# Two-layer trunk of token mixers and gated FFNs, split-precision matmuls

A Trainium2 kernel in raw Bass, and a series of changes to it. Each change is traced through the code, then its result is given.

The kernel keeps 256 tokens of width 2048 in `xn` as two halves of 128 rows and streams weight slots through the four-place ring `raw`. For each slot the scalar engine copies `raw` to `hi` and raises `hi_ready`, the vector engine writes the remainder to `lo` and raises `lo_ready`, and the tensor engine multiplies with both and raises `slot_used`. At the start the tensor engine transposes the norm vectors through `aux` into `vecs` and the chunks of `xn` through `start_bank`, and `h_hi_of` and `h_lo` turn those chunks into the scaled pair held in `act`. The value, query and key products, the stick-breaking attention, the gated recurrence, the pooling and the FFN layers then share the PSUM tensors `main` and `aux`. Every engine runs its own program, and only counted semaphores order one engine against another.

## The inputs

The reference program's inputs, by name, type and shape:

~~~text
x: float32 [1, 256, 2048]
mix_norm: float32 [2, 2048]
ffn_norm: float32 [2, 2048]
final_norm: float32 [2048]
ab_w_in: float32 [1, 2048, 7168]
lb_logits: float32 [2, 1024]
hg_out_norm: float32 [1, 128]
ab_w_out: float32 [1, 2048, 2048]
pool_w: float32 [1, 4, 512, 512]
pool_scale: float32 [1, 2048]
ffn_w_gate: float32 [2, 2048, 5632]
ffn_w_up: float32 [2, 2048, 5632]
ffn_w_down: float32 [2, 5632, 2048]
~~~

## The kernel

This version passes the check below. Parts that the changes do not touch are left out, as marked.

~~~python
from contextlib import ExitStack, contextmanager
import concourse.bass as bass
from concourse import mybir
F32 = mybir.dt.float32
F32R = mybir.dt.float32r
U32 = mybir.dt.uint32
ALU = mybir.AluOpType
ACT = mybir.ActivationFunctionType
AX = mybir.AxisListType
P = 128
TOKENS = 256
D = 2048
DT = D // P
FFN = 5632
HEADS = 8
PAIRS = HEADS // 2
EPS = 1e-6
RING = 4
COLS = 256
DEPTH = 8
SLOT = DEPTH * COLS
QA, FA, IA, GA, QB, KB, VB = (1024 * n for n in range(7))
UNITS = (4, 4, 3)
WIDE = 512
WINDOWS = (2, 4, 8, 16)
GROUPS = len(WINDOWS)
SPILL = 16
HG_LINKS = 30
LEVELS = 7
S_V, J_V = (0, 12), (0, 5)
S_QK, J_QK = (4, 8, 16, 20), (1, 3, 6, 8)
HG_SLOTS, HG_JOBS = 8, 4
S_HG, J_HG = 24, 10
X_HG = 2 * PAIRS
S_OUTB, J_OUTB = S_HG + HG_SLOTS * PAIRS, J_HG + HG_JOBS * PAIRS
S_OUTA, J_OUTA = S_OUTB + 8, J_OUTB + 4
UNIT_ALL = sum(UNITS)
FFN_SLOTS = 8 * UNIT_ALL + 4 * UNIT_ALL
FFN_JOBS = 2 * UNIT_ALL + 4 * len(UNITS)
S_FFN0, J_FFN0 = S_OUTA + 8, J_OUTA + 4
S_POOL, J_POOL = S_FFN0 + FFN_SLOTS, J_FFN0 + FFN_JOBS
S_FFN1, J_FFN1 = S_POOL + GROUPS, J_POOL + GROUPS
SLOTS, JOBS = S_FFN1 + FFN_SLOTS, J_FFN1 + FFN_JOBS
T_OUT, T_H0 = 0, 4
T_POOL = T_H0 + UNIT_ALL
T_MIX = T_POOL + 4
T_H1 = T_MIX + 4
T_HIDDEN = (T_H0, T_H1)
N_MIX0, N_FFN0, N_MIX1, N_FFN1, N_FINAL = range(5)
V_MIX, V_FFN, V_LB, V_HGN, V_ALL = 0, 32, 64, 80, 81
def ffn_groups(s0, j0):
    out, u = [], 0
    for n in UNITS:
        out.append((s0, j0, u, n))
        s0, j0, u = s0 + 12 * n, j0 + 2 * n + 4, u + n
    return out
class Count:
    def __init__(self, base, stride=0, i=0):
        self.base, self.stride, self.i = base, stride, i
    def __add__(self, k):
        return Count(self.base + k, self.stride, self.i)
    def times(self, k):
        return Count(self.base * k, self.stride * k, self.i)
    def lap(self):
        return Count(self.base // RING, self.stride // RING, self.i)
    @property
    def place(self):
        assert self.stride % RING == 0
        return self.base % RING
    @property
    def parity(self):
        assert self.stride % 2 == 0
        return self.base % 2
    @property
    def value(self):
        return self.base + self.i * self.stride if self.stride else self.base
def need(eng, semaphore, count):
    v = count.value if isinstance(count, Count) else count
    if not (isinstance(v, int) and v <= 0):
        eng.wait_ge(semaphore, v)
class Chain:
    def __init__(self, eng, sem):
        self.eng, self.sem, self.base, self.n, self.used = eng, sem, 0, 0, 0
    def link(self, ins):
        ins.then_inc(self.sem, 1)
        self.n += 1
    def settle(self):
        self.eng.wait_ge(self.sem, self.base + self.n)
# ... lines 89 to 96 left out
def one(tile):
    v = tile.value if isinstance(tile, Count) else tile
    return slice(v, v + 1) if isinstance(v, int) else bass.ds(v, 1)
def both(tile):
    v = tile.value
    return slice(v, v + 2) if isinstance(v, int) else bass.ds(v, 2)
def tiles_of(p):
    return both(p.times(2))
def trunk(nc, x, mix_norm, ffn_norm, final_norm, ab_w_in, lb_logits, hg_out_norm, ab_w_out,
          pool_w, pool_scale, w_gate, w_up, w_down, out):
    with ExitStack() as ctx:
        def sb(name, shape, dt=F32):
            return ctx.enter_context(nc.sbuf_tensor(name, shape, dt))
        def sem(name):
            return ctx.enter_context(nc.semaphore(name))
        def semaphores(name, n):
            return [sem(f"{name}{i}") for i in range(n)]
# ... lines 114 to 135 left out
        def pair(a):
            return work[:, a:a + 512].rearrange("p (c t) -> p c t", c=2)
# ... lines 138 to 157 left out
        window = work[:, 2048:3584].rearrange("p (g t) -> p g t", g=GROUPS)
        across = work[:, 3584:5632]
        squares = cross[:].rearrange("p c t -> p (c t)")
        main = ctx.enter_context(nc.psum_tensor("main", [P, 4, 512], F32))
        aux = ctx.enter_context(nc.psum_tensor("aux", [P, 4, 512], F32))
        def start_bank(n):
            return (main if n < 4 else aux)[:, n % 4, :].rearrange("p (c t) -> p c t", c=2)
        def bank(job):
            return main[:, 2 * job.parity:2 * job.parity + 2, :]
        x_loaded, raw_loaded = semaphores("x_loaded", 4), semaphores("raw_loaded", RING)
        out_scaled = semaphores("out_scaled", 4)
        ident_made = sem("ident_made")
        ones_made = sem("ones_made")
        pads_made = sem("pads_made")
        hi_ready = sem("hi_ready")
        cross_ready = sem("cross_ready")
        row_sq = sem("row_sq")
        row_rms = sem("row_rms")
        vec_T = sem("vec_T")
        vecs_ready = sem("vecs_ready")
        lb_diff = sem("lb_diff")
        lb_ready = sem("lb_ready")
        h_hi = sem("h_hi")
        wt_ready = sem("wt_ready")
        sb_hi = sem("sb_hi")
# ... lines 183 to 191 left out
        job_emptied = sem("job_emptied")
        row_rstd = sem("row_rstd")
        diag_ready = sem("diag_ready")
        rstd_bc = sem("rstd_bc")
# ... lines 196 to 239 left out
        def _(sp):
            x_rows = x[0].rearrange("(h p) d -> p h d", p=P)
            def load_x(c):
                sp.dma_start(xn[:, :, WIDE * c:WIDE * (c + 1)], x_rows[:, :, WIDE * c:WIDE * (c + 1)]
                             ).then_inc(x_loaded[c], 16)
            def load(s, src, depth):
                need(sp, lo_ready, s + (1 - RING))
                size = depth * src.shape[-1]
                dst = raw[:, s.place, 0:size].rearrange("p (k c) -> p k c", k=depth)
                sp.dma_start(dst, src).then_inc(raw_loaded[s.place], 16)
            def block_rows(w, row, depth, col):
                return w[row:row + depth * P, bass.ds(col, COLS)].rearrange("(k p) c -> p k c", p=P)
            def wide_rows(w, row, col, depth=4):
                return w[row:row + depth * P, col:col + WIDE].rearrange("(k p) c -> p k c", p=P)
            def first_half(a):
                return raw[:, 0, 1024 * a:1024 * (a + 1)].rearrange("p (k c) -> p k c", k=2)
            sp.dma_start(vrows[V_MIX:V_MIX + 32, :], mix_norm.rearrange("l (t p) -> (l t) p", p=P)
                         ).then_inc(mix_loaded, 16)
            load_x(0)
            sp.dma_start(first_half(0), wide_rows(ab_w_in[0], 0, VB, 2)).then_inc(raw_first, 16)
# ... lines 260 to 298 left out
                                 wide_rows(w_down[layer], WIDE * (u0 + i), WIDE * m), 4)
                    if layer == 1 and u0 == 0:
                        sp.wait_ge(job_emptied, J_POOL + GROUPS)
                        sp.dma_start(across, final_norm.partition_broadcast(P)).then_inc(final_loaded, 16)
            for h in range(2):
                for n, (a, b) in enumerate(((0, 3 * WIDE), (3 * WIDE, D))):
                    sp.wait_ge(out_scaled[2 * h + n], 1)
                    sp.dma_start(out[0, h * P:(h + 1) * P, a:b], xn[:, h, a:b]).then_inc(out_stored, 16)
            sp.wait_ge(out_stored, 4 * 16)
        @block.gpsimd
        def _(pool):
            chain = Chain(pool, pool_chain)
            nc.gpsimd.memset(ones[:], 1.0).then_inc(ones_made, 1)
            chain.link(nc.gpsimd.memset(ident[:], 0.0))
            chain.link(nc.gpsimd.memset(tri[:], 1.0))
            chain.link(nc.gpsimd.memset(lmask[:], 1.0))
            chain.link(nc.gpsimd.memset(eps[:], EPS))
            chain.settle()
            nc.gpsimd.affine_select(out=ident[:], in_=ident[:], compare_op=ALU.not_equal, fill=1.0, base=0,
                                    pattern=[[-1, P]], channel_multiplier=1).then_inc(ident_made, 1)
            chain.link(nc.gpsimd.affine_select(out=tri[:, 0, :], in_=tri[:, 0, :], compare_op=ALU.is_gt, fill=0.0,
                                               base=0, pattern=[[-1, P]], channel_multiplier=1))
            chain.link(nc.gpsimd.affine_select(out=tri[:, 1, :], in_=tri[:, 1, :], compare_op=ALU.is_ge, fill=0.0,
                                               base=0, pattern=[[1, P]], channel_multiplier=-1))
            for lv in range(LEVELS):
                h = 1 << lv
                m = lmask[:, lv, :].rearrange("p (n j) -> p n j", j=h)
                chain.link(nc.gpsimd.affine_select(out=m, in_=m, compare_op=ALU.is_ge, fill=0.0, base=0,
                                                   pattern=[[-2 * h, 64 // h], [0, h]], channel_multiplier=1))
            chain.settle()
            for lv in range(LEVELS):
                h = 1 << lv
                m = lmask[:, lv, :].rearrange("p (n j) -> p n j", j=h)
                chain.link(nc.gpsimd.affine_select(out=m, in_=m, compare_op=ALU.is_ge, fill=0.0, base=h - 1,
                                                   pattern=[[2 * h, 64 // h], [0, h]], channel_multiplier=-1))
            chain.link(nc.gpsimd.memset(sg, 0.0))
            chain.link(nc.gpsimd.memset(kp, 0.0))
            chain.link(nc.gpsimd.memset(reset, 0.0))
            chain.settle()
            chain.link(nc.gpsimd.memset(reset2[:, :, P:P + 1], 1.0))
            nc.gpsimd.memset(reset2[:, :, W2 - 1:W2], 1.0).then_inc(pads_made, 1)
            pool.wait_ge(hg_out, PAIRS)
            for g, w in enumerate(WINDOWS):
                chain.link(nc.gpsimd.memset(window[:, g, :], 1.0 / w))
            chain.settle()
            for g, w in enumerate(WINDOWS):
                for t in range(w - 1):
                    chain.link(nc.gpsimd.memset(window[:, g, t:t + 1], 1.0 / (t + 1)))
            tiles = ((0, 2 * P), (2 * P, P))
            chain.settle()
            for g in range(GROUPS):
                for at, width in tiles:
                    m = window[:, g, at:at + width]
                    chain.link(nc.gpsimd.affine_select(out=m, in_=m, compare_op=ALU.is_ge, fill=0.0, base=0,
                                                       pattern=[[1, width]], channel_multiplier=-1))
            chain.settle()
            for g, w in enumerate(WINDOWS):
                for at, width in tiles:
                    m = window[:, g, at:at + width]
                    chain.link(nc.gpsimd.affine_select(out=m, in_=m, compare_op=ALU.is_ge, fill=0.0, base=w - 1,
                                                       pattern=[[-1, width]], channel_multiplier=1))
            chain.settle()
            for g in range(GROUPS):
                for at, width in tiles:
                    m = window[:, g, at:at + P]
                    nc.gpsimd.tensor_tensor(m, m, ident[:], ALU.subtract).then_inc(windows_made, 1)
        @block.scalar
        def _(sc):
            def copy(out_, in_):
                return nc.scalar.copy(out_, in_)
            def split(s):
                need(sc, raw_loaded[s.place], (s.lap() + 1).times(16))
                need(sc, slot_used, s + (1 - RING))
                copy(hi[:, s.place, :], raw[:, s.place, :]).then_inc(hi_ready, 1)
            def take_cross(s, job):
                need(sc, slot_used, s + 1)
                need(sc, job_emptied, job)
                copy(cross[:], bank(job)[:, :, TOKENS:]).then_inc(cross_ready, 1)
            def sigmoid(out_, in_, scale=1.0):
                return nc.scalar.activation(out_, in_, ACT.Sigmoid, scale=scale)
            def root(out_, in_, scale):
                return nc.scalar.activation(out_, in_, ACT.Sqrt, bias=eps[:, 0:1], scale=scale)
            for src, at, n in ((ffn_norm.rearrange("l (t p) -> (l t) p", p=P), V_FFN, 32),
                               (lb_logits.rearrange("l (t p) -> (l t) p", p=P), V_LB, 16),
                               (hg_out_norm, V_HGN, 1)):
                sc.dma_start(vrows[at:at + n, :], src).then_inc(vec_loaded, 16)
            sc.wait_ge(vec_T, 1)
            copy(vecs[:, 0:V_FFN], aux[:, 2, 0:V_FFN]).then_inc(vecs_ready, 1)
            sc.wait_ge(vecs_ready, 1)
            def h_hi_of(c):
                sc.wait_ge(x_T, c + 1)
                for d in range(4):
                    nc.scalar.mul(act[:, 4 * c + d, 0, :], start_bank(2 * c + d // 2)[:, d % 2, :],
                                  vecs[:, V_MIX + 4 * c + d:V_MIX + 4 * c + d + 1]).then_inc(h_hi, 1)
            h_hi_of(0)
            sc.wait_ge(raw_first, 16)
            copy(hi[:, 0, 0:1024], raw[:, 0, 0:1024]).then_inc(hi_first, 1)
            h_hi_of(1)
            sc.wait_ge(raw_loaded[0], 16)
            copy(hi[:, 0, 1024:], raw[:, 0, 1024:]).then_inc(hi_ready, 1)
            split(Count(1))
            sc.wait_ge(vec_T, 2)
            copy(vecs[:, V_FFN:], aux[:, 3, V_FFN:V_ALL]).then_inc(vecs_ready, 1)
            h_hi_of(2)
            split(Count(2))
            h_hi_of(3)
            split(Count(3))
            split(Count(4))
            for h in range(2):
                if h == 0:
                    for c in range(4):
                        sc.wait_ge(x_loaded[c], 16)
                else:
                    sc.wait_ge(row_sq, 1)
                nc.scalar.activation(junk, xn[:, h, :], ACT.Square, accum_out=rows[:, h:h + 1]).then_inc(row_sq, 1)
                split(Count(5 + h))
            sc.wait_ge(ident_made, 1)
            sc.wait_ge(row_sq, 2)
            root(rows, rows, 1.0 / D).then_inc(row_rms, 1)
            sc.wait_ge(lb_diff, 1)
            sigmoid(lbs[:, 0, :], lbs[:, 1, :]).then_inc(lb_ready, 1)
            def sb_after(s):
                for p in range(PAIRS):
                    done = S_QK[p] + 4
                    if s == done:
                        if p == 0:
                            sc.wait_ge(pads_made, 1)
                            sc.wait_ge(z_scale_made, 2)
                        sc.wait_ge(z_done, p + 1)
                        sigmoid(sg2[:, :, 0:P], aux[:, 1:3, 0:P], z_scale[:, 0, 0:1])
                        sigmoid(sg2[:, :, P + 1:W2 - 1], aux[:, 1:3, P:3 * P], z_scale[:, 0, 1:2])
                        sigmoid(kp2[:, :, 0:P], aux[:, 1:3, 0:P], z_scale[:, 1, 0:1])
                        sigmoid(kp2[:, :, P + 1:W2 - 1], aux[:, 1:3, P:3 * P], z_scale[:, 1, 1:2]).then_inc(sb_sig, 1)
                    if s == done + 2:
                        sc.wait_ge(w_T, p + 1)
                        copy(att_sb, aux[:, 1:3, 0:3 * P]).then_inc(wt_ready, 1)
                    if s == done + 3:
                        sc.wait_ge(sb_pv, p + 1)
                        copy(mid[:, 8 + 2 * p:10 + 2 * p, 0, :], aux[:, 3, :].rearrange("p (h t) -> p h t", h=2)
                             ).then_inc(sb_hi, 1)
            for v in range(2):
                for c in range(4):
                    if v == 1 or c == 3:
                        split(Count(S_V[v] + c + RING))
                    sb_after(S_V[v] + c)
                for p in (2 * v, 2 * v + 1):
                    for j in range(4):
                        s = S_QK[p] + j
                        if j % 2:
                            take_cross(Count(s), Count(J_QK[p] + j // 2))
                        split(Count(s + RING))
                        sb_after(s)
            def hg_own(p, j):
                s, job = p.times(HG_SLOTS) + (S_HG + j), p.times(HG_JOBS) + (J_HG + j // 2)
                if j in (1, 3, 7):
                    take_cross(s, job)
# ... lines 455 to 464 left out
            def hg_last(p, j):
                if j == 0:
                    need(sc, level_done, p.times(LEVELS + 1) + (LEVELS + 1))
                    copy(att_cross, aux[:, 2, 0:2 * P].rearrange("p (h t) -> p h t", h=2)).then_inc(cross_att, 1)
                if j == 1:
                    need(sc, hg_pv, p + 1)
# ... lines 471 to 475 left out
                if j == 3:
                    need(sc, hg_o, p + 1)
                    copy(mid[:, tiles_of(p), 0, :], xl[0]).then_inc(hg_hi, 1)
            for j in range(HG_SLOTS):
                hg_own(Count(0), j)
# ... lines 481 to 485 left out
            def take_hi(k, dst, gain):
                sc.wait_ge(turned, k + 1)
                if gain is None:
                    copy(dst, aux[:, 2:4, :].rearrange("p b (d t) -> p (b d) t", t=TOKENS)).then_inc(turn_hi, 1)
                    return
                for d in range(4):
# ... lines 492 to 494 left out
            def take_hidden(layer, u, u_local):
                take_hi(T_HIDDEN[layer] + u, mid[:, 4 * u_local:4 * u_local + 4, 0, :], None)
            def take_x(k, m, gain):
                take_hi(k, act[:, 4 * m:4 * m + 4, 0, :], gain + 4 * m)
            def square(norm, m):
                for h in range(2):
                    need(sc, sq_done, 8 * (norm - 1) + 2 * m + h)
                    nc.scalar.activation(squares, xn[:, h, WIDE * m:WIDE * (m + 1)], ACT.Square,
                                         accum_out=ssq[:, h, m:m + 1]).then_inc(sq_done, 1)
            def row_root(norm):
                sc.wait_ge(row_sum, norm)
                root(norms[:, norm, :], norms[:, norm, :], 1.0 / D).then_inc(row_rms, 1)
# ... lines 507 to 516 left out
            def gate_root(s, job, u):
                sc.wait_ge(slot_used, s + 1)
                for h in range(2):
                    norm = N_FFN0 if job < J_FFN1 else N_FFN1
                    sigmoid(sig[:, h, :], bank(Count(job))[:, h, :], norms[:, norm, h:h + 1]).then_inc(gate_sig, 1)
            for layer, (s_ffn, j_ffn) in enumerate(((S_FFN0, J_FFN0), (S_FFN1, J_FFN1))):
# ... lines 523 to 533 left out
                for g, (s0, j0, u0, n) in enumerate(ffn_groups(s_ffn, j_ffn)):
                    for i in range(n):
                        first = u0 + i == 0
                        for b in range(8):
                            s = s0 + 8 * i + b
                            if b == 3:
                                if first:
                                    sc.wait_ge(row_rstd, 2 * layer + 2)
                                gate_root(s, j0 + 2 * i, u0 + i)
                            split(Count(s + RING))
# ... lines 544 to 568 left out
            row_root(N_FINAL)
            sc.wait_ge(row_rstd, N_FINAL + 1)
            sc.wait_ge(x_gained, 3)
            nc.scalar.mul(xn[:, 1, 0:3 * WIDE], xn[:, 1, 0:3 * WIDE],
                          norms[:, N_FINAL, 1:2]).then_inc(out_scaled[2], 1)
        @block.vector
        def _(ve):
            V = nc.vector
            chain = Chain(ve, dve_chain)
            def mul(out_, a, b):
                return V.tensor_tensor(out_, a, b, ALU.mult)
            def split(s):
                need(ve, hi_ready, s + 1)
                V.tensor_tensor(lo[:, s.place, :], raw[:, s.place, :], hi[:, s.place, :].bitcast(F32),
                                ALU.subtract).then_inc(lo_ready, 1)
            def empty(out_, s, job, crosses):
                need(ve, cross_ready, crosses + 1)
                V.tensor_tensor(out_, bank(job)[:, :, 0:TOKENS], cross[:], ALU.add).then_inc(job_emptied, 1)
            def divide(a, job):
                need(ve, job_emptied, job + 1)
                mul(a, a, rstd2).then_inc(divided, 1)
            def add_residual(s, job, m):
                need(ve, slot_used, s + 1)
                xs = xn[:, :, WIDE * m:WIDE * (m + 1)]
                V.tensor_tensor(xs, xs, bank(job), ALU.add).then_inc(job_emptied, 1)
            def h_lo(c):
                for d in range(4):
                    ve.wait_ge(h_hi, 4 * c + 2 * (d // 2) + 2)
                    V.scalar_tensor_tensor(act[:, 4 * c + d, 1, :], start_bank(2 * c + d // 2)[:, d % 2, :],
                                           vecs[:, V_MIX + 4 * c + d:V_MIX + 4 * c + d + 1],
                                           act[:, 4 * c + d, 0, :].bitcast(F32), ALU.mult, ALU.subtract
                                           ).then_inc(h_ready, 1)
            h_lo(0)
            ve.wait_ge(hi_first, 1)
            V.tensor_tensor(lo[:, 0, 0:1024], raw[:, 0, 0:1024], hi[:, 0, 0:1024].bitcast(F32),
                            ALU.subtract).then_inc(lo_first, 1)
            h_lo(1)
            ve.wait_ge(hi_ready, 1)
            V.tensor_tensor(lo[:, 0, 1024:], raw[:, 0, 1024:], hi[:, 0, 1024:].bitcast(F32),
                            ALU.subtract).then_inc(lo_ready, 1)
            split(Count(1))
            h_lo(2)
            split(Count(2))
            h_lo(3)
            split(Count(3))
            split(Count(4))
            split(Count(5))
            ve.wait_ge(vecs_ready, 2)
            V.tensor_tensor(lbs[:, 1, :], vecs[:, V_LB:V_LB + HEADS], vecs[:, V_LB + HEADS:V_LB + 2 * HEADS],
                            ALU.subtract).then_inc(lb_diff, 1)
            ve.wait_ge(row_rms, 1)
            V.reciprocal(rows, rows).then_inc(row_rstd, 1)
            ve.wait_ge(row_rstd, 1)
            for h in range(2):
                V.tensor_scalar(diag[:, h, :], ident[:], rows[:, h:h + 1], None, ALU.mult).then_inc(diag_ready, 1)
            for n, sign in enumerate((1.0, -1.0)):
                V.tensor_scalar(z_scale[:, n, :], rows, sign * float(P) ** -0.5, None, ALU.mult
                                ).then_inc(z_scale_made, 1)
            def sb_after(s):
                for p in range(PAIRS):
                    done = S_QK[p] + 4
                    if s == done:
                        ve.wait_ge(sb_sig, p + 1)
                        for at in (0, P + 1 + P):
                            a, b = kp2[:, :, at:at + P], sg2[:, :, at:at + P]
                            chain.link(V.tensor_tensor(a, a, tri[:, 1:2, :].to_broadcast((P, 2, P)), ALU.max))
                            chain.link(V.tensor_tensor(b, b, tri[:, 0:1, :].to_broadcast((P, 2, P)), ALU.mult))
                        chain.settle()
                        chain.link(V.tensor_tensor_scan(cum[:, ::-1], kp[:, ::-1], reset[:, ::-1], 0.0,
                                                        ALU.mult, ALU.add))
                        chain.settle()
                        mul(sg[:, 0:2 * W2 - 1], sg[:, 0:2 * W2 - 1], cum[:, 1:2 * W2]).then_inc(w_ready, 1)
                    if s == done + 3:
                        ve.wait_ge(sb_hi, p + 1)
                        V.tensor_tensor(mid[:, 8 + 2 * p:10 + 2 * p, 1, :],
                                        aux[:, 3, :].rearrange("p (h t) -> p h t", h=2),
                                        mid[:, 8 + 2 * p:10 + 2 * p, 0, :].bitcast(F32), ALU.subtract).then_inc(sb_out, 1)
            def keep_values(dst, s, job, width):
                need(ve, slot_used, s + 1)
                for n in range(2):
                    ins = V.tensor_scalar(dst[:, :, n, :],
                                          bank(job)[:, n, 0:width].rearrange("p (h v) -> p h v", v=P),
                                          rows[:, n:n + 1], None, ALU.mult)
                    if n == 0:
                        chain.link(ins)
                ins.then_inc(job_emptied, 1)
            for v in range(2):
                for c in range(4):
                    s = S_V[v] + c
                    if v == 1 or c == 2:
                        split(Count(s + RING))
                    if c == 3:
                        need(ve, sb_pv, 2 * v)
                        keep_values(values, Count(s), Count(J_V[v]), WIDE)
                        if v == 0:
                            split(Count(s + RING))
                    sb_after(s)
                for p in (2 * v, 2 * v + 1):
                    for j in range(4):
                        s = S_QK[p] + j
                        job, crosses = Count(J_QK[p] + j // 2), Count(2 * p + j // 2)
                        if j == 1:
                            need(ve, z_done, p)
                            empty(q, Count(s), job, crosses)
                        if j == 3:
                            if p == 0:
                                ve.wait_ge(rstd_bc, 1)
                                chain.link(V.tensor_copy(rstd[:], aux[:, 3, 0:TOKENS]))
                                ve.wait_ge(lb_ready, 1)
                                chain.link(V.tensor_scalar(lbs[:, 1, :], lbs[:, 0, :], -1.0, 1.0, ALU.mult, ALU.add))
                                chain.settle()
                            empty(k, Count(s), job, crosses)
# ... lines 681 to 683 left out
            def halves(a, lv):
                return a.rearrange("p h (n two j) -> p (h n) two j", two=2, j=1 << lv)
            def level(p, lv):
                h, n = 1 << lv, TOKENS >> lv
                X, Q, K, A, B = (halves(a, lv) for a in (xl[lv % 2], q, k, pre, suf))
                need(ve, level_done, p.times(LEVELS + 1) + (lv - 1))
                chain.link(mul(X[:, :, 0, :], K[:, :, 0, :], B[:, :, 0, :]))
                if lv > 0:
                    chain.settle()
                mul(X[:, :, 1, :], Q[:, :, 1, :], A[:, :, 1, :]).then_inc(x_level, 1)
                if lv > 1:
                    keep_level(lv - 2)
# ... lines 696 to 700 left out
            def keep_level(lv):
                h = 1 << lv
                o = att_own.rearrange("p g (n two j) -> p g n two j", two=2, j=h)[:, :, :, 1, :]
                m = lmask[:, lv:lv + 1, :].rearrange("p a (n j) -> p a n j", j=h).to_broadcast((P, 4, 64 // h, h))
                d = aux[:, 1 + lv % 2, 0:4 * 64].rearrange("p (g n j) -> p g n j", g=4, j=h)
                V.copy_predicated(o, m.bitcast(U32), d).then_inc(level_kept, 1)
            def hg_own(p, j):
                s, job = p.times(HG_SLOTS) + (S_HG + j), p.times(HG_JOBS) + (J_HG + j // 2)
                if j == 1:
# ... lines 710 to 720 left out
                    chain.settle()
                    V.tensor_scalar(k, pre, -1.0, 1.0, ALU.mult, ALU.add).then_inc(f_ready, 1)
                elif j == 3:
                    empty(xl[1], s, job, p.times(3) + (X_HG + 1))
# ... lines 725 to 729 left out
                    need(ve, q_sig, p + 1)
                    mul(q, q, xl[1]).then_inc(q_ready, 1)
                    need(ve, q_ready, p + 1)
                elif j == 5:
# ... lines 734 to 744 left out
                elif j == 7:
# ... lines 746 to 750 left out
                    need(ve, g_sig, p + 1)
                    mul(gate, gate, vT).then_inc(g_ready, 1)
                elif j == 4:
                    need(ve, f_ready, p + 1)
# ... lines 755 to 765 left out
            def hg_last(p, j):
# ... lines 767 to 781 left out
                if j == 3:
                    need(ve, hg_hi, p + 1)
                    V.tensor_tensor(mid[:, tiles_of(p), 1, :], xl[0], mid[:, tiles_of(p), 0, :].bitcast(F32),
                                    ALU.subtract).then_inc(hg_out, 1)
            for j in range(HG_SLOTS):
                hg_own(Count(0), j)
# ... lines 788 to 795 left out
            def take_lo(k, dst, gain):
                ve.wait_ge(turn_hi, k + 1)
                if gain is None:
                    V.tensor_tensor(dst[:, :, 1, :], aux[:, 2:4, :].rearrange("p b (d t) -> p (b d) t", t=TOKENS),
                                    dst[:, :, 0, :].bitcast(F32), ALU.subtract).then_inc(turn_taken, 1)
                    return
                for d in range(4):
# ... lines 803 to 809 left out
            def take_hidden(layer, u, u_local):
                take_lo(T_HIDDEN[layer] + u, mid[:, 4 * u_local:4 * u_local + 4, :, :], None)
            def take_x(k, m, gain):
                take_lo(k, act[:, 4 * m:4 * m + 4, :, :], gain + 4 * m)
            def sum_rows(norm):
                ve.wait_ge(sq_done, 8 * norm)
                V.tensor_reduce(norms[:, norm, :], ssq[:], AX.X, ALU.add).then_inc(row_sum, 1)
            def invert(norm):
                ve.wait_ge(row_rms, norm + 1)
                V.reciprocal(norms[:, norm, :], norms[:, norm, :]).then_inc(row_rstd, 1)
            def gate_out(job, u, norm):
                for h in range(2):
# ... lines 822 to 848 left out
            def mix_in(g):
                ve.wait_ge(mix_done, g + 1)
                xs = xn[:, :, WIDE * g:WIDE * (g + 1)]
                V.tensor_tensor(xs, xs, aux[:, 0:2, :], ALU.add).then_inc(x_mixed, 1)
# ... lines 853 to 867 left out
            for layer, (s_ffn, j_ffn) in enumerate(((S_FFN0, J_FFN0), (S_FFN1, J_FFN1))):
                norm = (N_FFN0, N_FFN1)[layer]
                if layer == 1:
                    ve.wait_ge(scale_loaded, 16)
                    for g in range(GROUPS):
# ... lines 873 to 878 left out
                        else:
                            sum_rows(N_MIX1)
                            invert(N_MIX1)
                            ve.wait_ge(row_rstd, N_MIX1 + 1)
                            keep_z(g)
                            split(Count(S_POOL + g + RING))
                            take_x(T_POOL + 3, 3, V_MIX + DT)
                for g, (s0, j0, u0, n) in enumerate(ffn_groups(s_ffn, j_ffn)):
                    for i in range(n):
                        first = u0 + i == 0
                        for b in range(8):
                            s = s0 + 8 * i + b
                            if b == 3:
                                if first:
                                    invert(norm)
                                    ve.wait_ge(row_rstd, norm + 1)
                                gate_out(Count(j0 + 2 * i), UNIT_ALL * layer + u0 + i, norm)
                            if b == 7:
# ... lines 897 to 931 left out
            invert(N_FINAL)
            ve.wait_ge(row_rstd, N_FINAL + 1)
            ve.wait_ge(x_gained, 3)
            chain.settle()
            V.tensor_scalar(xn[:, 0, 0:3 * WIDE], xn[:, 0, 0:3 * WIDE], norms[:, N_FINAL, 0:1], None,
                            ALU.mult).then_inc(out_scaled[0], 1)
            ve.wait_ge(job_emptied, JOBS)
            for h in range(2):
                xs = xn[:, h, 3 * WIDE:]
                V.scalar_tensor_tensor(xs, xs, norms[:, N_FINAL, h:h + 1], across[:, 3 * WIDE:],
                                       ALU.mult, ALU.mult).then_inc(out_scaled[2 * h + 1], 1)
        @block.tensor
        def _(pe):
# ... lines 945 to 957 left out
            def turn(out_, in_):
                return nc.tensor.transpose(out_, in_, ident[:])
            def turn_x(c):
                pe.wait_ge(x_loaded[c], 16)
                for d in range(4):
                    for h in range(2):
                        ins = turn(start_bank(2 * c + d // 2)[:, d % 2, h * P:(h + 1) * P],
                                   xn[:, h, (4 * c + d) * P:(4 * c + d + 1) * P])
                ins.then_inc(x_T, 1)
            def weigh(o, v0, v1, a00, a01, a11):
                mm(o[:, 0:P], v0, a00, start=True, stop=False)
                mm(o[:, P:2 * P], v0, a01, start=False, stop=False)
                return mm(o[:, P:2 * P], v1, a11, start=False, stop=True)
            def sb_after(s):
                for p in range(PAIRS):
                    done = S_QK[p] + 4
                    if s == done:
                        pe.wait_ge(divided, p + 1)
                        for h in range(2):
                            mm(aux[:, 1 + h, 0:P], q[:, h, 0:P], k[:, h, 0:P], start=True, stop=True)
                            ins = mm(aux[:, 1 + h, P:3 * P], q[:, h, P:], k[:, h, :], start=True, stop=True)
                        ins.then_inc(z_done, 1)
                    if s == done + 2:
                        pe.wait_ge(w_ready, p + 1)
                        for h in range(2):
                            for n, at in enumerate((0, P + 1, 2 * P + 1)):
                                ins = turn(aux[:, 1 + h, n * P:(n + 1) * P], sg2[:, h, at:at + P])
                        ins.then_inc(w_T, 1)
                    if s == done + 3:
                        pe.wait_ge(wt_ready, p + 1)
                        pe.wait_ge(job_emptied, J_V[p // 2] + 1)
                        need(pe, sb_out, p)
                        for h in range(2):
                            v0, v1 = (values[:, 2 * (p % 2) + h, n, :] for n in range(2))
                            ins = weigh(aux[:, 3, h * TOKENS:(h + 1) * TOKENS], v0, v1,
                                        *(att[:, h, n, :] for n in range(3)))
                        ins.then_inc(sb_pv, 1)
            def wide(s, job, lhs, k0, first, last):
                if first:
                    need(pe, job_emptied, job - 1)
                pe.wait_ge(hi_ready, s + 1)
                at = s % RING
                for c in range(2):
                    for h in range(2):
                        o = bank(Count(job))[:, h, :]
                        for n in range(4):
                            w_hi = hi[:, at, n * WIDE:(n + 1) * WIDE]
                            mm(o, lhs[:, k0 + n, c, h * P:(h + 1) * P], w_hi,
                               start=(first and c == 0 and n == 0), stop=False)
                pe.wait_ge(lo_ready, s + 1)
                for h in range(2):
                    o = bank(Count(job))[:, h, :]
                    for n in range(4):
                        w_lo = lo[:, at, n * WIDE:(n + 1) * WIDE]
                        ins = mm(o, lhs[:, k0 + n, 0, h * P:(h + 1) * P], w_lo, start=False,
                                 stop=(last and n == 3))
                ins.then_inc(slot_used, 1)
            def wide_tiles(s, job, lhs, k0, tiles):
                at = s % RING
                for n in tiles:
                    w_hi, w_lo = (a[:, at, n * WIDE:(n + 1) * WIDE] for a in (hi, lo))
                    for h in range(2):
                        o = bank(Count(job))[:, h, :]
                        t_hi, t_lo = (lhs[:, k0 + n, c, h * P:(h + 1) * P] for c in range(2))
                        mm(o, t_hi, w_hi, start=(n == 0), stop=False)
                        mm(o, t_hi, w_lo, start=False, stop=False)
                        ins = mm(o, t_lo, w_hi, start=False, stop=False)
                return ins
            def natural(s, job, k0, first, last):
                if first:
                    need(pe, job_emptied, job + (-1))
                need(pe, lo_ready, s + 1)
                for n in range(DEPTH):
                    w_hi, w_lo = (a[:, s.place, n * COLS:(n + 1) * COLS] for a in (hi, lo))
                    for h in range(2):
                        o = bank(job)[:, h, 0:COLS]
                        t_hi, t_lo = (act[:, k0 + n, c, h * P:(h + 1) * P] for c in range(2))
                        mm(o, t_hi, w_hi, start=(first and n == 0), stop=False)
                        mm(o, t_hi, w_lo, start=False, stop=False)
                        ins = mm(o, t_lo, w_hi, start=False, stop=(last and n == DEPTH - 1))
                ins.then_inc(slot_used, 1)
            pe.wait_ge(ones_made, 1)
            for n in range(12):
                mm(aux[:, 1, 0:P], ones[:], ones[:], start=True, stop=True)
            pe.wait_ge(ident_made, 1)
            pe.wait_ge(mix_loaded, 16)
            nc.tensor.transpose(aux[:, 2, 0:V_FFN], vrows[0:V_FFN, :], ident[0:V_FFN, 0:V_FFN]).then_inc(vec_T, 1)
            turn_x(0)
            turn_x(1)
            pe.wait_ge(vec_loaded, 3 * 16)
            nc.tensor.transpose(aux[:, 3, 0:V_ALL], vrows[0:V_ALL, :], ident[0:V_ALL, 0:V_ALL]).then_inc(vec_T, 1)
            for v in range(2):
                for c in range(4):
                    s = S_V[v] + c
                    if s == 0:
                        pe.wait_ge(lo_first, 1)
                        pe.wait_ge(h_ready, 2)
                        wide_tiles(0, 0, act, 0, (0, 1))
                        pe.wait_ge(vecs_ready, 1)
                        turn_x(2)
                        pe.wait_ge(h_ready, 4)
                        pe.wait_ge(lo_ready, 1)
                        wide_tiles(0, 0, act, 0, (2, 3)).then_inc(slot_used, 1)
                    else:
                        if v == 0:
                            pe.wait_ge(h_ready, 4 * (c + 1))
                        wide(s, J_V[v], act, 4 * c, c == 0, c == 3)
                    if s == 0:
                        pe.wait_ge(vecs_ready, 2)
                        turn_x(3)
                    sb_after(s)
                for p in (2 * v, 2 * v + 1):
                    for j in range(4):
                        slot(Count(S_QK[p] + j), Count(J_QK[p] + j // 2), act, DEPTH * (j % 2), DEPTH,
                             j % 2 == 0, j % 2 == 1)
                        if p == 0 and j == 0:
                            pe.wait_ge(diag_ready, 2)
                            mm(aux[:, 3, 0:TOKENS], ones[:], diag.rearrange("p h t -> p (h t)"), start=True, stop=True
                               ).then_inc(rstd_bc, 1)
                        sb_after(S_QK[p] + j)
            def level(p, lv):
# ... lines 1079 to 1082 left out
                X = xl[lv % 2]
                for h in range(2):
                    if lv == LEVELS:
                        ins = mm(aux[:, 2, h * P:(h + 1) * P], X[:, h, 0:P], X[:, h, P:], start=True, stop=True)
                        continue
                    for n in range(2):
# ... lines 1089 to 1141 left out
            pe.wait_ge(sb_out, PAIRS)
            def turn_wide(k, src):
                need(pe, turn_taken, k)
                for d in range(4):
                    for h in range(2):
                        at = (d % 2) * TOKENS + h * P
                        ins = turn(aux[:, 2 + d // 2, at:at + P], src[:, h, d * P:(d + 1) * P])
                ins.then_inc(turned, 1)
            def turn_hidden(layer, u, job):
                pe.wait_ge(job_emptied, job + 1)
                turn_wide(T_HIDDEN[layer] + u, hid)
            def turn_xn(k, m):
                turn_wide(k, xn[:, :, WIDE * m:WIDE * (m + 1)])
            def mix(g):
# ... lines 1156 to 1159 left out
                Z = zt[g % 2]
                mm(aux[:, 0, :], window[:, g, 0:P], Z[:, 0, :], start=True, stop=True)
                mm(aux[:, 1, :], window[:, g, 2 * P:], Z[:, 1, :], start=True, stop=False)
                mm(aux[:, 1, :], window[:, g, P:2 * P], Z[:, 0, :], start=False, stop=True).then_inc(mix_done, 1)
            for j in range(8):
                wide(S_OUTB + j, J_OUTB + j // 2, mid, 8 + 4 * (j % 2), j % 2 == 0, j % 2 == 1)
# ... lines 1166 to 1215 left out
_INS = ["x", "mix_norm", "ffn_norm", "final_norm", "ab_w_in", "lb_logits", "hg_out_norm", "ab_w_out",
        "pool_w", "pool_scale", "ffn_w_gate", "ffn_w_up", "ffn_w_down"]
def kernel(**inputs):
# ... lines 1219 to 1223 left out
    for name in _INS:
        a = np.ascontiguousarray(inputs[name])
        arrays[f"in_{name}"] = a
        args.append(nc.dram_tensor(f"in_{name}", a.shape, mybir.dt.from_np(a.dtype), kind="ExternalInput").ap())
    args.append(nc.dram_tensor("out_0", (1, TOKENS, D), F32, kind="ExternalOutput").ap())
# ... lines 1229 to 1231 left out
~~~

## The check

Each version is built for the chip and then run in the instruction-level simulator with its race detector on. The run must end, and the outputs must be finite and agree with the reference within bounds. A version can fail by a data race (a PSUM bank conflict among them), a semaphore race, a deadlock, NaN or inf, wrong values, a read of memory that it has not written, or a refusal by the build. The simulator fills memory that was never written with NaN and refuses most reads of bytes that still belong to an earlier tile.

## Change 1, to the kernel above

~~~diff
--- before.py
+++ after.py
@@ -383,13 +383,14 @@
                                (hg_out_norm, V_HGN, 1)):
                 sc.dma_start(vrows[at:at + n, :], src).then_inc(vec_loaded, 16)
             sc.wait_ge(vec_T, 1)
-            copy(vecs[:, 0:V_FFN], aux[:, 2, 0:V_FFN]).then_inc(vecs_ready, 1)
+            copy(vecs[:], aux[:, 3, 0:V_ALL]).then_inc(vecs_ready, 1)
             sc.wait_ge(vecs_ready, 1)
             def h_hi_of(c):
                 sc.wait_ge(x_T, c + 1)
                 for d in range(4):
-                    nc.scalar.mul(act[:, 4 * c + d, 0, :], start_bank(2 * c + d // 2)[:, d % 2, :],
-                                  vecs[:, V_MIX + 4 * c + d:V_MIX + 4 * c + d + 1]).then_inc(h_hi, 1)
+                    ins = nc.scalar.mul(act[:, 4 * c + d, 0, :], start_bank(2 * c + d // 2)[:, d % 2, :],
+                                        vecs[:, V_MIX + 4 * c + d:V_MIX + 4 * c + d + 1])
+                ins.then_inc(h_hi, 1)
             h_hi_of(0)
             sc.wait_ge(raw_first, 16)
             copy(hi[:, 0, 0:1024], raw[:, 0, 0:1024]).then_inc(hi_first, 1)
~~~

The scalar engine's first `vecs` copy now takes all `V_ALL` columns from `aux[:, 3]` instead of `V_FFN` columns from `aux[:, 2]`, and `h_hi_of` increments `h_hi` once per chunk instead of once per tile. Two things are to be checked: whether `aux[:, 3, 0:V_ALL]` is written once `vec_T` reaches 1, and whether `h_hi` reaches each count that `h_lo` waits for.

The tensor engine raises `vec_T` twice. The first increment is on the transpose into `aux[:, 2, 0:V_FFN]`. After it come `turn_x(0)` and `turn_x(1)`, which fill `start_bank` 0 to 3, all in `main`, then `pe.wait_ge(vec_loaded, 3 * 16)`, and only then the transpose into `aux[:, 3, 0:V_ALL]` with the second increment. The twelve earlier matmuls write `aux[:, 1, 0:P]`. The scalar copy still stands behind `sc.wait_ge(vec_T, 1)`. A count of 1 orders it after the write of `aux[:, 2]` alone, so it reads 81 columns of `aux[:, 3]` that have not been written.

`h_hi` now rises four times in all, while `h_lo(0)` awaits 2 and then 4. Counts 3 and 4 come from `h_hi_of(2)` and `h_hi_of(3)`, which need `turn_x(2)`. That call stands behind `pe.wait_ge(lo_first, 1)`, and `lo_first` follows `h_lo(0)`, so this circle would also stop the run. The scalar engine reaches the `vecs` copy before its first `h_hi_of`, so the read of unwritten PSUM is met first.

Verdict: it reads memory that it has not written, or goes out of bounds.

Result: the version read memory that it had not written, or went out of bounds.

~~~text
RuntimeError: Attempt to read data for psum tensor aux (id: 2) accessed memory that's uninitialized
~~~

## Change 2, to the kernel above

~~~diff
--- before.py
+++ after.py
@@ -411,7 +411,6 @@
                 else:
                     sc.wait_ge(row_sq, 1)
                 nc.scalar.activation(junk, xn[:, h, :], ACT.Square, accum_out=rows[:, h:h + 1]).then_inc(row_sq, 1)
-                split(Count(5 + h))
             sc.wait_ge(ident_made, 1)
             sc.wait_ge(row_sq, 2)
             root(rows, rows, 1.0 / D).then_inc(row_rms, 1)
@@ -438,8 +437,7 @@
                              ).then_inc(sb_hi, 1)
             for v in range(2):
                 for c in range(4):
-                    if v == 1 or c == 3:
-                        split(Count(S_V[v] + c + RING))
+                    split(Count(S_V[v] + c + RING))
                     sb_after(S_V[v] + c)
                 for p in (2 * v, 2 * v + 1):
                     for j in range(4):
~~~

The scalar engine's `split(Count(5 + h))` calls leave the row-square loop, and its value loop now calls `split(Count(S_V[v] + c + RING))` at every `c`. Two things are to be checked: whether `hi_ready` can reach the count that the vector engine's `split(Count(5))` needs before the scalar engine waits on `lb_diff`, and whether the scalar engine splits each slot exactly once.

Before the row-square loop the scalar engine raises `hi_ready` once for slot 0 and once in each of `split(Count(1))` to `split(Count(4))`, which makes 5. The loop now adds none. Next on that queue come `root` and `sc.wait_ge(lb_diff, 1)`, and the value loop with the next split stands behind that wait. The vector engine runs `split(Count(5))`, whose `need(ve, hi_ready, s + 1)` asks for 6, ahead of the subtraction that raises `lb_diff`. The scalar engine holds `hi_ready` at 5 until `lb_diff` is 1, and the vector engine holds `lb_diff` at 0 until `hi_ready` is 6. The `diag` multiplications lie behind the vector wait, so the tensor engine stops at `pe.wait_ge(diag_ready, 2)` as well.

With `v` at 0 the value loop splits slots 4, 5, 6 and 7, while `split(Count(4))` still stands in front. Slot 4 is split twice, and its second increment would bring `hi_ready` to 6 before slot 5 is copied. That second fault lies behind the `lb_diff` wait, so the deadlock comes first.

Verdict: it deadlocks.

Result: the version deadlocked.

~~~text
DeadlockException: Deadlock detected!
simulate(): machine quiescent with 65 timeline(s) still parked — deadlock:
  core 0 I-2340: parked on SemWait { wait: SyncWait { sync_type: semaphore, id: 115, ant_name: Some("hi_ready"), wait_mode: sem_ge_imm, wait_value: Some(6), wait_reg: None }, receive_overhead_ns: 7 }
  core 0 I-2342: parked on DeviceAcquire { device: Engine { engine: DVE, component: WAIT_STAGE }, role: OTHER, parts: DeviceParts { mask: 65535, mode: 0 } }
  core 0 I-2344: parked on DeviceAcquire { device: Engine { engine: DVE, component: WAIT_STAGE }, role: OTHER, parts: DeviceParts { mask: 65535, mode: 0 } }
  core 0 I-2346: parked on DeviceAcquire { device: Engine { engine: DVE, component: WAIT_STAGE }, role: OTHER, parts: DeviceParts { mask: 65535, mode: 0 } }
[cut]
~~~

## Change 3, to the kernel above

~~~diff
--- before.py
+++ after.py
@@ -167,7 +167,6 @@
         x_loaded, raw_loaded = semaphores("x_loaded", 4), semaphores("raw_loaded", RING)
         out_scaled = semaphores("out_scaled", 4)
         ident_made = sem("ident_made")
-        ones_made = sem("ones_made")
         pads_made = sem("pads_made")
         hi_ready = sem("hi_ready")
         cross_ready = sem("cross_ready")
@@ -308,8 +307,8 @@
         @block.gpsimd
         def _(pool):
             chain = Chain(pool, pool_chain)
-            nc.gpsimd.memset(ones[:], 1.0).then_inc(ones_made, 1)
             chain.link(nc.gpsimd.memset(ident[:], 0.0))
+            chain.link(nc.gpsimd.memset(ones[:], 1.0))
             chain.link(nc.gpsimd.memset(tri[:], 1.0))
             chain.link(nc.gpsimd.memset(lmask[:], 1.0))
             chain.link(nc.gpsimd.memset(eps[:], EPS))
@@ -1036,9 +1035,6 @@
                         mm(o, t_hi, w_lo, start=False, stop=False)
                         ins = mm(o, t_lo, w_hi, start=False, stop=(last and n == DEPTH - 1))
                 ins.then_inc(slot_used, 1)
-            pe.wait_ge(ones_made, 1)
-            for n in range(12):
-                mm(aux[:, 1, 0:P], ones[:], ones[:], start=True, stop=True)
             pe.wait_ge(ident_made, 1)
             pe.wait_ge(mix_loaded, 16)
             nc.tensor.transpose(aux[:, 2, 0:V_FFN], vrows[0:V_FFN, :], ident[0:V_FFN, 0:V_FFN]).then_inc(vec_T, 1)
~~~

The twelve matmuls of `ones` into `aux[:, 1, 0:P]` and the semaphore `ones_made` are removed, and the memset of `ones` joins the Pool chain after that of `ident`. Two things are to be checked: whether the `rstd_bc` matmul is ordered after the memset of `ones` by the remaining semaphores, and whether every later use of `aux[:, 1]` is independent of the removed writes.

The memset of `ones` is the second of five linked Pool instructions: `ident`, `ones`, `tri`, `lmask` and `eps`. The following `chain.settle()` waits for a count of 5, which needs all five to have completed, and the `affine_select` that raises `ident_made` is issued behind that wait. The tensor engine passes `pe.wait_ge(ident_made, 1)` ahead of its first transpose, and the `rstd_bc` matmul comes later in the same program, after `pe.wait_ge(diag_ready, 2)` for its other operand. The memset is therefore complete when `ones` is read.

The removed matmuls carried no increment. The next writer of their bank is `turn_x(2)`: `start_bank(5)` is `aux[:, 1]`, and four transposes fill its columns 0 to 511 before `x_T` reaches 3 and `h_hi_of(2)` reads them. The later stick-breaking products write `0:P` and `P:3 * P` with `start=True`. As the Trainium skill's page "PSUM — Partial Sum Buffer" states, such a matmul clears the bank's written bits and overwrites its output, so it adds nothing left from before. No value that is read depends on the removed writes.

Verdict: it passes the check.

Result: the version passed the check.

## Change 4, on top of change 3

~~~diff
--- before.py
+++ after.py
@@ -410,7 +410,6 @@
                 else:
                     sc.wait_ge(row_sq, 1)
                 nc.scalar.activation(junk, xn[:, h, :], ACT.Square, accum_out=rows[:, h:h + 1]).then_inc(row_sq, 1)
-                split(Count(5 + h))
             sc.wait_ge(ident_made, 1)
             sc.wait_ge(row_sq, 2)
             root(rows, rows, 1.0 / D).then_inc(row_rms, 1)
@@ -437,8 +436,7 @@
                              ).then_inc(sb_hi, 1)
             for v in range(2):
                 for c in range(4):
-                    if v == 1 or c == 3:
-                        split(Count(S_V[v] + c + RING))
+                    split(Count(S_V[v] + c + RING))
                     sb_after(S_V[v] + c)
                 for p in (2 * v, 2 * v + 1):
                     for j in range(4):
@@ -591,12 +589,14 @@
                 xs = xn[:, :, WIDE * m:WIDE * (m + 1)]
                 V.tensor_tensor(xs, xs, bank(job), ALU.add).then_inc(job_emptied, 1)
             def h_lo(c):
+                ve.wait_ge(h_hi, c + 1)
                 for d in range(4):
-                    ve.wait_ge(h_hi, 4 * c + 2 * (d // 2) + 2)
-                    V.scalar_tensor_tensor(act[:, 4 * c + d, 1, :], start_bank(2 * c + d // 2)[:, d % 2, :],
-                                           vecs[:, V_MIX + 4 * c + d:V_MIX + 4 * c + d + 1],
-                                           act[:, 4 * c + d, 0, :].bitcast(F32), ALU.mult, ALU.subtract
-                                           ).then_inc(h_ready, 1)
+                    ins = V.scalar_tensor_tensor(act[:, 4 * c + d, 1, :], start_bank(2 * c + d // 2)[:, d % 2, :],
+                                                 vecs[:, V_MIX + 4 * c + d:V_MIX + 4 * c + d + 1],
+                                                 act[:, 4 * c + d, 0, :].bitcast(F32), ALU.mult, ALU.subtract)
+                    if d < 3:
+                        chain.link(ins)
+                ins.then_inc(h_ready, 1)
             h_lo(0)
             ve.wait_ge(hi_first, 1)
             V.tensor_tensor(lo[:, 0, 0:1024], raw[:, 0, 0:1024], hi[:, 0, 0:1024].bitcast(F32),
~~~

The scalar engine's splits of slots 5 and 6 move into its value loop, which now splits at every `c`, while `h_lo` waits once for `h_hi` at `c + 1` and increments `h_ready` once per chunk. Two things are to be checked: whether `h_hi` at `c + 1` covers all four tiles that `h_lo` reads, and whether `h_ready` reaches each count that the tensor engine awaits.

In the version it starts from, `h_hi_of` raises `h_hi` after every tile, four times per chunk, and this diff leaves that alone. `h_lo(0)` now waits for 1, which the first `nc.scalar.mul` alone supplies. `start_bank(0)` is one bank of `main` and holds tiles 0 and 1. The vector engine's first instruction reads tile 0 there while the scalar engine's second `mul` reads tile 1 in the same bank, on the same 128 partitions, with no semaphore between them. The Trainium skill's page "PSUM — Partial Sum Buffer" counts two reads by different engines in one bank and quadrant as a collision. Tiles 1 to 3 of `act[:, 4 * c + d, 0, :]` are also read before their writes are awaited.

`h_ready` now rises four times in all, while the tensor engine awaits `4 * (c + 1)`, which is 8 at `c` of 1, so it would stop there. The scalar engine also reaches its `lb_diff` wait with `hi_ready` at 5, while the vector engine's `split(Count(5))` needs 6. Both stops lie behind `h_lo(0)`, so the bank conflict is met first.

Verdict: it fails with a data race.

Result: the version failed with a data race.

~~~text
PsumBankConflict: PSUM bank conflict (core 0): DVE READ(main) and the earlier Activation READ(main) both use PSUM bank 0, partitions 0-31, and nothing orders them: the earlier instruction is Activation instruction #6 and engine DVE is only synchronized with Activation instructions through #5. Two engines may not access one 2048-byte PSUM bank within the same 32-partition quadrant at the same time, reads included and whether or not their bytes overlap (here partitions 0-127 on Activation and 0-127 on DVE): the bank is one single-ported RAM per partition and the hardware does not arbitrate. On trn2 the NEFF runs to completion and NRT reports TRAINIUM_NC_ERROR_TYPE_PSUM_COLLISION (NRT_EXEC_COMPLETED_WITH_ERR, code 1004), a colliding read can return corrupted data and a colliding Activation or DVE write is mostly dropped; measured for every pairing of a PE write, an Activation read or write and a DVE read or write in one block, clean across quadrants and across banks. Order the two with a semaphore wait, or put them on different banks. (neuron-cc's scheduler fences such pairs, in a pass concourse does not run; Tile serializes the accesses to each PSUM bank.)
[cut]
~~~

## Change 5, on top of change 3

~~~diff
--- before.py
+++ after.py
@@ -377,18 +377,20 @@
                 return nc.scalar.activation(out_, in_, ACT.Sigmoid, scale=scale)
             def root(out_, in_, scale):
                 return nc.scalar.activation(out_, in_, ACT.Sqrt, bias=eps[:, 0:1], scale=scale)
-            for src, at, n in ((ffn_norm.rearrange("l (t p) -> (l t) p", p=P), V_FFN, 32),
+            for src, at, n in ((mix_norm.rearrange("l (t p) -> (l t) p", p=P), V_MIX, 32),
+                               (ffn_norm.rearrange("l (t p) -> (l t) p", p=P), V_FFN, 32),
                                (lb_logits.rearrange("l (t p) -> (l t) p", p=P), V_LB, 16),
                                (hg_out_norm, V_HGN, 1)):
                 sc.dma_start(vrows[at:at + n, :], src).then_inc(vec_loaded, 16)
             sc.wait_ge(vec_T, 1)
-            copy(vecs[:, 0:V_FFN], aux[:, 2, 0:V_FFN]).then_inc(vecs_ready, 1)
+            copy(vecs[:], aux[:, 3, 0:V_ALL]).then_inc(vecs_ready, 1)
             sc.wait_ge(vecs_ready, 1)
             def h_hi_of(c):
                 sc.wait_ge(x_T, c + 1)
                 for d in range(4):
-                    nc.scalar.mul(act[:, 4 * c + d, 0, :], start_bank(2 * c + d // 2)[:, d % 2, :],
-                                  vecs[:, V_MIX + 4 * c + d:V_MIX + 4 * c + d + 1]).then_inc(h_hi, 1)
+                    ins = nc.scalar.mul(act[:, 4 * c + d, 0, :], start_bank(2 * c + d // 2)[:, d % 2, :],
+                                        vecs[:, V_MIX + 4 * c + d:V_MIX + 4 * c + d + 1])
+                ins.then_inc(h_hi, 1)
             h_hi_of(0)
             sc.wait_ge(raw_first, 16)
             copy(hi[:, 0, 0:1024], raw[:, 0, 0:1024]).then_inc(hi_first, 1)
~~~

The scalar queue now also loads `mix_norm` into `vrows`, the first `vecs` copy takes all `V_ALL` columns from `aux[:, 3]`, and `h_hi_of` increments `h_hi` once per chunk. Two things are to be checked: whether `vec_T` at 1 means that `aux[:, 3, 0:V_ALL]` holds the transpose of a fully loaded `vrows`, and whether `h_hi` reaches each count that `h_lo` awaits.

The `sp` program loads `mix_norm` into `vrows[V_MIX:V_MIX + 32, :]` and raises `mix_loaded`. The scalar program, whose first executed statements are its DMAs, now loads the same rows and raises `vec_loaded`, with no wait in front. The Trainium skill's page "DMA: Bandwidth & Descriptors" leaves only a waited semaphore to order DMAs of different queues, and none is waited here, so two writes of `vrows` race. Both carry the same `mix_norm` rows, so on a chip this pair alone leaves the same bytes; it is the detector's rule that it breaks. Four loads now bring `vec_loaded` to 64, so `pe.wait_ge(vec_loaded, 3 * 16)` no longer proves that `vrows` is full. `vec_T` at 1 still marks the transpose into `aux[:, 2]`, so the new copy reads `aux[:, 3]` unwritten.

`h_hi` now rises once per chunk, four times in all, while `h_lo(1)` begins by awaiting 6, a count that is never reached. The copy and the `h_hi` increments both come after the scalar DMAs are issued, so the race on `vrows` is met first.

Verdict: it fails with a data race.

Result: the version failed with a data race.

~~~text
RaceCondition: Single-core race (core 0)
WRITE(vrows) without proper synchronization with prior op WRITE(vrows) that updates mix_loaded to 16, but this WRITE only waited on mix_loaded >= 0. Both are SDMA packets (numbered per (queue, engine) ring, over the whole run, in the order their producers registered them): prior is packets on HWDGE queue of SP (qSPDynamicHW) engines 0,1,2,3,4,5,6,7,8,9,10,11,12,13,14,15 (#0 on engine 0); current is packets on HWDGE queue of Activation (qActDynamicHW) engines 0,1,2,3,4,5,6,7,8,9,10,11,12,13,14,15 (#0 on engine 0): different DMA queues, and nothing but a waited semaphore orders packets across qu [cut]
[cut]
~~~
